# A change to a kernel

A Trainium2 kernel in raw Bass. Each change is traced through the code before it is run; then its result is given, and at the end why.

## The inputs

From the reference program:

~~~python
D_MODEL = 1024
BATCH = 1
SEQ = 512
DEPTH = 1
CHUNK = 64
Q_BLOCK = 128
HEAD_DIM = 64
N_HEADS_SPARSE = 8
N_HEADS_SB = 8
W_SPARSE = N_HEADS_SPARSE * HEAD_DIM
W_SB = N_HEADS_SB * HEAD_DIM
N_IDX_HEADS = 8
IDX_DIM = 64
INDEX_TOPK = 256
N_BUCKETS = 32
MAX_DISTANCE = 128
D_FF = -(-8 * D_MODEL // (3 * 256)) * 256
RMS_EPS = 1e-6
IN_SIZES = (W_SPARSE, W_SPARSE, W_SPARSE,
            N_IDX_HEADS * IDX_DIM, IDX_DIM, N_IDX_HEADS,
            W_SB, W_SB, W_SB,
            D_MODEL, D_MODEL)
IN_WIDTH = sum(IN_SIZES)
kernel_name = 'hybrid_dsa_stickbreaking_block'
_drawn_inputs = setup_inputs
def setup_inputs(seed: int = 0) -> dict:
    key = jax.random.key(seed)
    ks = jax.random.split(key, 16)
    f32 = jnp.float32
    def w(k, shape, fan_in):
        return jax.random.normal(k, shape, f32) * fan_in ** -0.5
    def gain(k):
        return 1.0 + 0.05 * jax.random.normal(k, (DEPTH, D_MODEL), f32)
    return {
        'x': jax.random.normal(ks[0], (BATCH, SEQ, D_MODEL), f32),
        'w_in': w(ks[1], (DEPTH, D_MODEL, IN_WIDTH), D_MODEL),
        'w_branch_sparse': w(ks[2], (DEPTH, W_SPARSE, D_MODEL), W_SPARSE),
        'w_branch_sb': w(ks[3], (DEPTH, W_SB, D_MODEL), W_SB),
        'w_out': w(ks[4], (DEPTH, D_MODEL, D_MODEL), D_MODEL),
        'w_gate_up': w(ks[5], (DEPTH, D_MODEL, 2 * D_FF), D_MODEL),
        'w_down': w(ks[6], (DEPTH, D_FF, D_MODEL), D_FF),
        'g_pre_mix': gain(ks[7]),
        'g_post_mix': gain(ks[8]),
        'g_pre_ffn': gain(ks[9]),
        'g_post_ffn': gain(ks[10]),
        'rel_bias': 0.5 * jax.random.normal(ks[11], (N_BUCKETS, N_HEADS_SPARSE), f32),
    }
def setup_inputs(seed=0):
    import zlib
    import numpy as np
    out = dict(_drawn_inputs(seed))
    spreads = {}
    factors = {}
    for name, (base, spread) in spreads.items():
        noise = np.random.default_rng([zlib.crc32(name.encode()), seed]).standard_normal(out[name].shape)
        drawn = base * np.exp(spread * noise) if base else spread * noise
        out[name] = __import__('jax').numpy.asarray(drawn.astype(out[name].dtype))
    for name, factor in factors.items():
        out[name] = (out[name] * factor).astype(out[name].dtype)
    return out
~~~

## The kernel

This version passes the check below. Parts that the changes do not touch are left out, as marked.

~~~python
import math
from contextlib import ExitStack
import numpy as np
import concourse.bass as bass
from concourse import mybir
F32 = mybir.dt.float32
F32R = mybir.dt.float32r
ACT = mybir.ActivationFunctionType
ALU = mybir.AluOpType
P = 128
D, S = 1024, 512
KC = D // P
TB = S // P
HD = 64
HEADS = 8
PAIRS = HEADS // 2
CHUNK = 64
TOPK = min(256, S // 4)
FF = -(-8 * D // (3 * 256)) * 256
FC = FF // P
EPS = 1e-6
BUCKETS, MAX_DISTANCE = 32, 128
W = HEADS * HD
COL_QA, COL_KA, COL_VA, COL_QI = 0, W, 2 * W, 3 * W
# ... lines 25 to 29 left out
KW = HD + HEADS
T_QI = 0
# ... lines 32 to 35 left out
T_MIX = T_GA + KC
T_OUT = T_MIX + 2 * KC
T_UP = T_OUT + KC
T_DOWN = T_UP + 2 * FC
T_END = T_DOWN + FC
PACK = {4: 0, 3: 512, 1: 896, 2: 1024}
# ... lines 42 to 48 stand in the diff
    exact = half // 2
    n = abs(rel)
    if n >= exact:
        ratio = np.float32(np.log(np.float32(n) / np.float32(exact))) / np.float32(math.log(MAX_DISTANCE / exact))
        n = min(half - 1, exact + int(ratio * np.float32(half - exact)))
    return (half if rel > 0 else 0) + n
def bias_runs():
    runs = []
    for e in range(383):
        b = t5_bucket(e - 255)
        if runs and runs[-1][0] == b:
            runs[-1][2] = e + 1
        else:
            runs.append([b, e, e + 1])
    runs[-1][2] = 384
    return runs
def build(nc, x, w_in, w_branch_sparse, w_branch_sb, w_out, w_gate_up, w_down,
          g_pre_mix, g_post_mix, g_pre_ffn, g_post_ffn, rel_bias, out):
    ctx = ExitStack()
    def sem(name):
        return ctx.enter_context(nc.semaphore(name))
    top = [0]
    def sb(name, cols, dt=F32, rows=P):
        shape = [rows] + (list(cols) if isinstance(cols, (list, tuple)) else [cols])
        t = nc.alloc_sbuf_tensor_at(name, shape, dt, offset=base + top[0])
        top[0] += -(-int(np.prod(shape[1:])) * 4 // 32) * 32
        return t
    base = -(-nc.sbuf_base // 32) * 32
    h_hi, h_lo = sb("h_hi", [KC, S], F32R), sb("h_lo", [KC, S], F32R)
    raw = sb("raw", [4, 1024])
    w_hi, w_lo = sb("w_hi", [2, 1024], F32R), sb("w_lo", [2, 1024], F32R)
    ident = sb("ident", P)
# ... lines 81 to 89 stand in the diff
    w_tok = sb("w_tok", [TB, HEADS])
    far = sb("far", HEADS)
    row_max, neg_max, p_sum, p_inv = (sb(n, [2, TB]) for n in ("row_max", "neg_max", "p_sum", "p_inv"))
    rel_t = sb("rel_t", BUCKETS, rows=HEADS)
    f_bias = sb("f_bias", 384, rows=HEADS)
    zeros8 = sb("zeros8", 384, rows=HEADS)
# ... lines 96 to 110 left out
    x_in = sb("x_in", [TB, D])
    qi_hi, qi_lo = sb("qi_hi", [PAIRS, S], F32R), sb("qi_lo", [PAIRS, S], F32R)
    ki_hi, ki_lo = sb("ki_hi", S, F32R), sb("ki_lo", S, F32R)
    wi_t = sb("wi_t", S)
    end = max(end, top[0])
    top[0] = zone1 + 4 * (16 * S + TB * 1024)
    kw_raw = sb("kw_raw", [KC, KW])
# ... lines 118 to 130 stand in the diff
    x1 = sb("x1", [TB, D])
    top[0] -= 4 * TB * D
    sig_a, sig_b = sb("sig_a", [2, S]), sb("sig_b", [2, S])
    top[0] += 4 * (TB * D - 4 * S)
    end = max(end, top[0])
    ps = ctx.enter_context(nc.psum_tensor("ps", [P, 8, 512], F32))
    flat = ps[:, :, :].rearrange("p b n -> p (b n)")
    def bank(b, cols=512):
        return ps[:, b, 0:cols]
    Z = [2 * 512, 5 * 512]
    def z(s, a, b):
        return flat[:, Z[s] + a:Z[s] + b]
# ... lines 143 to 151 stand in the diff
    sq, va, sd, rs = ([sem(f"{n}{k}") for k in range(4)] for n in ("sq", "va", "sd", "rs"))
    xn, tr_done, hhi, hlo = sem("xn"), sem("tr_done"), sem("hhi"), sem("hlo")
    const, const_gp, const_ve, tri_in = sem("const"), sem("const_gp"), sem("const_ve"), sem("tri_in")
    kwhi, kwlo, kw_done, kihi, kilo, ki_dup, wi_done, wtok = (
        sem(n) for n in ("kwhi", "kwlo", "kw_done", "kihi", "kilo", "ki_dup", "wi_done", "wtok"))
    qihi = sem("qihi")
    iz, irelu, iacc = sem("iz"), sem("irelu"), sem("iacc")
    tk_max, tk_rep, mask_done = sem("tk_max"), sem("tk_rep"), sem("mask_done")
    v_done, va_out, vb_out = sem("v_done"), sem("va_out"), sem("vb_out")
    passed = sem("passed")
    qkhi, qklo, vhi, vlo = sem("qkhi"), sem("qklo"), sem("vhi"), sem("vlo")
    zdone, soft, s_ok, ahi, alo, cdone, edone, odone, ohi, olo = (
        sem(n) for n in ("zdone", "soft", "s_ok", "ahi", "alo", "cdone", "edone", "odone", "ohi", "olo"))
    bmask, logits, negmax, pexp, pinv, pnorm, ptr, pthi, ptlo = (
        sem(n) for n in ("bmask", "logits", "negmax", "pexp", "pinv", "pnorm", "ptr", "pthi", "ptlo"))
    sig, gated, mixed, mhi, mlo = (sem(n) for n in ("sig", "gated", "mixed", "mhi", "mlo"))
    kdone, ynorm, x1_dve, x1_pool = sem("kdone"), sem("ynorm"), sem("x1_dve"), sem("x1_pool")
    summed, wsb_in, y_scaled = sem("summed"), sem("wsb_in"), sem("y_scaled")
    silu_done, act_done, dhi, dlo = sem("silu_done"), sem("act_done"), sem("dhi"), sem("dlo")
    x1_in, rows_in, y_done, stored = sem("x1_in"), sem("rows_in"), [sem("y_done0"), sem("y_done1")], sem("stored")
    out_rows = out[0].rearrange("(t p) d -> p t d", p=P)
    x_rows = x[0].rearrange("(t p) d -> p t d", p=P)
    win = w_in[0].rearrange("(c p) n -> p c n", p=P)
# ... lines 175 to 177 left out
    wo = w_out[0].rearrange("(c p) n -> p c n", p=P)
    wd = w_down[0].rearrange("(c p) n -> p c n", p=P)
    block = ctx.enter_context(nc.Block())
    def at(i, n=1):
# ... lines 182 to 191 stand in the diff
                sp.wait_ge(wlo, (d - 1) * 2)
            if not isinstance(d, int) or d >= 1:
                sp.wait_ge(raw_in, d * 32)
            if first:
                first(d, j)
            for u in range(2):
                dst, s = src(raw[:, at((d % 2) * 2 + u), :], j, u)
                sp.dma_start(dst, s).then_inc(raw_in, 16)
        def cols(w, first, step_j, step_u):
            def src(dst, j, u):
                return dst.rearrange("p o (c n) -> p (o c) n", c=KC), w[:, :, at(first + j * step_j + u * step_u, P)]
            return src
# ... lines 204 to 210 stand in the diff
        pair(1, 1, cols(win, COL_QI, 2 * P, P))
        loop(T_QKB, PAIRS, cols(win, COL_QB, P, W))
        sp.wait_ge(f_out, 1)
        sp.dma_start(f_dram, f_bias[:, :]).then_inc(f_out, 16)
        sp.wait_ge(f_out, 17)
        sp.dma_start(f_copies, f_dram.unsqueeze(1).to_broadcast([HEADS, P, 384])).then_inc(f_out, 16)
        def v_rows(dst, j, u):
            d2 = dst.rearrange("p o (s n) -> p (o s) n", s=2)
            rows = w_in[0][at((2 * j + u) * P, P), :]
# ... lines 220 to 223 left out
        sp.wait_ge(f_out, 33)
        pair(T_GA // 2, 0, cols(win, COL_GA, 2 * P, P))
        def toeplitz_rows(j):
            for h in range(2):
                sp.wait_ge(bmask, j * 2 + (h + 1))
# ... lines 229 to 238 left out
        def branch_sb(d, j):
            for u in range(2):
                d2 = raw[:, at((d % 2) * 2 + u), :].rearrange("p o (c n) -> p (o c) n", c=KC)
                sp.dma_start(d2[:, 4:8, :], wbr[1][:, :, at((2 * j + u) * P, P)]).then_inc(wsb_in, 16)
            sp.wait_ge(wsb_in, j * 32 + 32)
# ... lines 244 to 246 left out
        pair(T_OUT // 2 - 1, KC // 2 - 1, branch, branch_sb)
        def rows(w):
            def src(dst, j, u):
                return dst.rearrange("p o n -> p (o n)"), w[at((2 * j + u) * P, P), :]
            return src
        loop(T_OUT, KC // 2, rows(w_out[0]))
        sp.wait_ge(mlo, 2 + KC)
        for t in range(TB):
# ... lines 255 to 264 stand in the diff
    def _(pe):
        mm = nc.tensor.matmul
        def weights(t):
            pe.wait_ge(whi, t + 1)
            pe.wait_ge(wlo, t + 1)
        def chunk_mms(acc, slot, c, first, last, a_hi_, a_lo_):
            whi_c = w_hi[:, slot, c * P:(c + 1) * P]
            wlo_c = w_lo[:, slot, c * P:(c + 1) * P]
            mm(acc, whi_c, a_hi_, start=first, stop=False)
            mm(acc, whi_c, a_lo_, start=False, stop=False)
            return mm(acc, wlo_c, a_hi_, start=False, stop=last)
# ... lines 276 to 281 stand in the diff
            if not isinstance(e, int) or e >= 2:
                pe.wait_ge(acc_free, e - 1)
            proj_part(acc, slot, 0, KC).then_inc(tile_done, 1)
        def token_block(t, slot, act_hi_, act_lo_, first, last):
            for p, (a, w) in enumerate(((act_hi_, w_hi), (act_hi_, w_lo), (act_lo_, w_hi))):
                for n in range(2):
                    ins = mm(bank(2 * t + n), a[:, t * P:(t + 1) * P], w[:, slot, n * 512:(n + 1) * 512],
                             start=first and p == 0, stop=last and p == 2)
            return ins
        def token_tile(slot, act_hi_, act_lo_, first, last, order=range(TB), before=None, signal=None):
# ... lines 292 to 298 left out
        def last_tiles(end, acts):
            weights(end - 2)
            for i, (u, t) in enumerate(((0, 0), (0, 1), (0, 2), (1, 0), (1, 1), (1, 2), (0, 3), (1, 3))):
                if i == 3:
                    weights(end - 1)
                ins = token_block(t, u, *acts[u], False, u == 1)
                if t == TB - 1:
# ... lines 306 to 335 stand in the diff
            ins = mm(ps[:, 7, t * HEADS:(t + 1) * HEADS], wi_t[HD:KW, t * P:(t + 1) * P],
                     ident[HD:KW, HD:KW], start=True, stop=True)
        ins.then_inc(wi_done, 1)
        for h in range(HEADS):
            j, r, s = h // 2, HD * (h % 2), h % 2
            if s == 0:
                pe.wait_ge(acc_free, j + 1)
            if h == 0:
                pe.wait_ge(kilo, 1)
            if h == 1:
                pe.wait_ge(ki_dup, 1)
# ... lines 347 to 349 left out
            for b in (3, 2, 1):
                n = (b + 1) * P
                dst = z(s, PACK[b + 1], PACK[b + 1] + n)
                for p, (q, k) in enumerate(((qi_hi, ki_hi), (qi_hi, ki_lo), (qi_lo, ki_hi))):
                    ins = mm(dst, q[r:r + HD, j, b * P:(b + 1) * P], k[r:r + HD, 0:n],
                             start=p == 0, stop=p == 2)
            ins.then_inc(iz, 1)
# ... lines 357 to 367 stand in the diff
            r = HD * h
            if h == 0:
                pe.wait_ge(qkhi, 2 * j + 2)
                pe.wait_ge(qklo, 2 * j + 2)
# ... lines 372 to 381 left out
        def sb_sums(j, h):
            pe.wait_ge(alo, j * 4 + (2 * h + 1))
            for k in range(TB):
                a = PACK[TB - k]
                for k2 in range(k, TB):
                    n, a2 = (TB - k2) * P, PACK[TB - k2]
                    o = a + (k2 - k) * P
                    for part in (a_hi, a_lo):
                        ins = mm(z(h, o, o + n), (neg_tri if k2 == k else neg_ones)[:, :],
                                 part[:, h, a2:a2 + n], start=False, stop=True, skip_group_check=True)
            ins.then_inc(cdone, 1)
# ... lines 393 to 399 left out
        def pair_tiles(g):
            t, e = T_QKA + g * 2, 3 * PAIRS + g * 2
            def part(u, c0, c1):
                if c0 == 0:
                    weights(t + u)
                    pe.wait_ge(acc_free, e + (u - 1))
                ins = proj_part(bank(u), u, c0, c1)
                if c1 == KC:
                    ins.then_inc(tile_done, 1)
# ... lines 409 to 415 left out
        def sb_iteration(j):
            tile = pair_tiles(j + 1)
            sb_scores(j, 0)
            tile(0, 0, 4)
# ... lines 420 to 427 stand in the diff
            sb_sums(j, 1)
        tile, tile2 = pair_tiles(0), pair_tiles(1)
        pe.wait_ge(va_out, 1)
        tile(0, 0, 6)
# ... lines 432 to 445 left out
        def sp_scores(j, h):
            r = HD * h
            if h == 0:
                pe.wait_ge(qkhi, 2 * (PAIRS + j) + 2)
                pe.wait_ge(qklo, 2 * (PAIRS + j) + 2)
                pe.wait_ge(olo, HEADS + 1)
# ... lines 452 to 458 left out
        def sp_turn(j, h):
            pe.wait_ge(pnorm, 2 * j + h + 1)
            pe.wait_ge(olo, 2 * PAIRS + 2 * j + h + 2)
            for k in range(TB):
                for b in range(k, TB):
                    o, a = PACK[TB - k] + (b - k) * P, PACK[b + 1] + k * P
                    ins = nc.tensor.transpose(z(1, o, o + P), e_buf[:, h, a:a + P], ident[:, :])
            ins.then_inc(ptr, 1)
        def sp_attend(j, h):
            if h == 0:
                pe.wait_ge(vhi, j + (PAIRS + 1))
                pe.wait_ge(vlo, j + (PAIRS + 1))
            pe.wait_ge(ptlo, j * 2 + (h + 1))
# ... lines 472 to 488 stand in the diff
        sp_scores(0, 0)
        sp_iteration(0, True, False)
        with pe.Fori(1, PAIRS - 1) as j:
            sp_iteration(j, False, False)
# ... lines 493 to 497 left out
        def branch_pair(j, first):
            for u in range(2):
                weights(T_MIX + 4 * j + 2 + u)
                pe.wait_ge(mixed, 2 * j + u + 1)
                if first and u == 0:
# ... lines 503 to 505 left out
                    pe.wait_ge(olo, 2 + 2 * HEADS)
                    branch(j, u, 3, 4).then_inc(tile_done, 1)
                else:
                    branch(j, u, 0, 8).then_inc(tile_done, 1)
        def gates(j):
            for u in range(2):
                weights(T_MIX + 4 * j + u)
                pe.wait_ge(sig, 4 * j + (u - 1))
                proj_part(bank(u), u, 0, KC).then_inc(tile_done, 1)
# ... lines 515 to 523 left out
        for c in range(KC - 2):
            pe.wait_ge(mlo, 2 + c + 1)
            weights(T_OUT + c)
            token_tile(c % 2, m_hi[:, c, :], m_lo[:, c, :], c == 0, False,
                       order=(2, 0, 1, 3) if c == 0 else range(TB),
# ... lines 529 to 547 stand in the diff
            pe.wait_ge(dhi, c + 1)
            pe.wait_ge(dlo, c + 1)
        def down(c, u, first):
            ready(c)
            token_tile(u, d_hi[:, u, :], d_lo[:, u, :], first, False).then_inc(tile_done, 1)
# ... lines 553 to 557 left out
        pe.wait_ge(dhi, FC)
        pe.wait_ge(dlo, FC)
        last_tiles(T_END, [(d_hi[:, u, :], d_lo[:, u, :]) for u in range(2)])
    @block.scalar
    def _(sc):
        run = nc.scalar.activation
        def split(d, u):
            sc.wait_ge(raw_in, d * 32 + 32)
            if not isinstance(d, int) or d >= 1:
                sc.wait_ge(tile_done, d * 2 + (u - 1))
            run(w_hi[:, at(u), :], raw[:, at((d % 2) * 2 + u), :], ACT.Copy).then_inc(whi, 1)
        def read_out(t, u, slot, scale):
            sc.wait_ge(tile_done, t + 1)
            run(proj[:, at(slot), :], ps[:, at(u), :], ACT.Copy, scale=scale).then_inc(acc_free, 1)
        def split_qk(g):
            sc.wait_ge(acc_free, g * 2 + (PAIRS + 2))
            if not isinstance(g, int) or g >= 1:
                sc.wait_ge(zdone, g * 2)
            run(q_hi[:, :].unsqueeze(1), proj[:, at(g * 2), :], ACT.Copy).then_inc(qkhi, 1)
            run(k_hi[:, :].unsqueeze(1), proj[:, at(g * 2 + 1), :], ACT.Copy).then_inc(qkhi, 1)
        def split_v(g):
            sc.wait_ge(vb_out, TB)
            if not isinstance(g, int) or g >= 1:
                sc.wait_ge(odone, g * 2)
            run(v_hi[:, :, :], v_tok[:, :, at((g * P + W) % (2 * W), P)], ACT.Copy).then_inc(vhi, 1)
        def square(k, t, src, dst):
            run(dst, src, ACT.Square, accum_out=sumsq[:, k * TB + t:k * TB + t + 1]).then_inc(sq[k], 1)
        def root(k, t):
# ... lines 586 to 611 stand in the diff
        for h in range(HEADS):
            s = h % 2
            sc.wait_ge(iz, h + 1)
            if h >= 2:
                sc.wait_ge(iacc, h - 1)
            run(relu_buf[:, s, 0:PACK[1]], z(s, 0, PACK[1]), ACT.Relu, scale=HD ** -0.5)
            run(relu_buf[:, s, PACK[2]:TRI], z(s, PACK[2], TRI), ACT.Relu, scale=HD ** -0.5).then_inc(irelu, 1)
# ... lines 619 to 625 left out
        for t in range(TB):
            sc.wait_ge(*((v_done, t + 1) if t < TB - 1 else (tile_done, T_V + KC)))
            run(v_tok[:, t, 0:W], bank(2 * t), ACT.Copy).then_inc(va_out, 1)
# ... lines 629 to 634 left out
        def out_hi(i, chunk, h, b):
            r = HD * h
            sc.wait_ge(odone, i + 1)
            run(o_hi[r:r + HD, at(chunk), :], ps[r:r + HD, b:b + 1, :], ACT.Copy).then_inc(ohi, 1)
        def softplus_parts(j, h, steps):
            e = e_buf[:, h, :]
            for i in steps:
                if i == 0:
                    sc.wait_ge(zdone, j * 2 + (h + 1))
                    ins = run(e, z(h, 0, TRI), ACT.Abs)
                else:
                    sc.wait_ge(soft, j * 6 + (3 * h + i))
                    ins = run(e, e, ACT.Exp, scale=-1.0) if i == 1 else run(e, e, ACT.Ln, bias=1.0)
                ins.then_inc(soft, 1)
        def breaks(j, h):
            sc.wait_ge(cdone, j * 2 + (h + 1))
            run(e_buf[:, h, :], z(h, 0, TRI), ACT.Exp).then_inc(edone, 1)
# ... lines 652 to 674 left out
        def softmax(j, h):
            sc.wait_ge(negmax, j * 2 + (h + 1))
# ... lines 677 to 680 left out
        def turned_hi(j, h):
            sc.wait_ge(ptr, j * 2 + (h + 1))
            run(a_hi[:, h, :], z(1, 0, TRI), ACT.Copy).then_inc(pthi, 1)
# ... lines 684 to 713 left out
        def gates(j):
            for u in range(2):
                sc.wait_ge(mlo, j * 2 + (u + 1))
                run(sig_a[:, at(u), :], proj[:, at(j * 2 + u), :], ACT.Sigmoid,
                    scale=HD ** 0.5 if u == 0 else 1.0).then_inc(sig, 1)
            for u in range(2):
                sc.wait_ge(tile_done, j * 4 + (T_MIX + u + 1))
                run(sig_b[:, u, :], bank(u), ACT.Sigmoid).then_inc(sig, 1)
        sc.wait_ge(acc_free, 7 * PAIRS)
# ... lines 723 to 730 left out
        for c in range(KC - 2):
            split((T_OUT + c + 2) // 2, c % 2)
        def square_sum(k, t, end_tile, blocks):
            if t < TB - 1:
                sc.wait_ge(kdone, blocks + t + 1)
            else:
                sc.wait_ge(tile_done, end_tile)
# ... lines 738 to 756 stand in the diff
        def up(j):
            for u in range(2):
                split(j * 2 + (T_UP // 2 + u + 1), 0)
                sc.wait_ge(act_done, j * 2 + (u + 1))
                run(silu[:, u, :], bank(2 * u), ACT.Silu).then_inc(silu_done, 1)
                split(j * 2 + (T_UP // 2 + u + 1), 1)
        with sc.Fori(0, FC // 2 - 1) as j:
# ... lines 764 to 767 left out
        with sc.Fori(0, FC // 2 - 1) as j:
            for u in range(2):
                split(j + (T_DOWN // 2 + 1), u)
                round_act(j * 2 + (u + 2), u)
        nc.scalar.preload_act_table(ACT.Sqrt)
        for t in range(TB):
            square_sum(3, t, T_END, TB - 1)
# ... lines 775 to 780 stand in the diff
                                compare_op=ALU.not_equal, fill=1.0).then_inc(const, 1)
        nc.gpsimd.memset(zeros8[:, :], 0.0).then_inc(const_gp, 1)
        nc.gpsimd.memset(tri_f[:, :], -1.0).then_inc(const_gp, 1)
# ... lines 784 to 793 stand in the diff
        def split_qk(g):
            for i, (lo, hi) in enumerate(((q_lo, q_hi), (k_lo, k_hi))):
                gp.wait_ge(qkhi, g * 2 + (i + 1))
                nc.gpsimd.tensor_tensor(lo[:, :].unsqueeze(1), proj[:, at(g * 2 + i), :], hi[:, :].unsqueeze(1), sub).then_inc(qklo, 1)
        def split_v(g):
            gp.wait_ge(vhi, g + 1)
            nc.gpsimd.tensor_tensor(v_lo[:, :, :], v_tok[:, :, at((g * P + W) % (2 * W), P)], v_hi[:, :, :], sub).then_inc(vlo, 1)
        def bias_and_mask(j, h):
            gp.wait_ge(toep_in[h], j * 16 + 16)
            gp.wait_ge(logits, j * 2 + (h + 1))
            for b in (3, 2, 0, 1):
# ... lines 805 to 807 left out
                ins = nc.gpsimd.tensor_tensor(bias_mask[:, a + near:a + end_], score[:, a + near:a + end_],
                                              toeplitz[:, h, skip:2 * P], ALU.add)
                if near:
                    nc.gpsimd.tensor_tensor(bias_mask[:, a:a + near], score[:, a:a + near],
                                            far[:, at(j * 2 + h)].to_broadcast([P, near]), ALU.add)
            ins.then_inc(bmask, 1)
        gp.sem_inc(bmask, 2)
        split(0, 0)
# ... lines 816 to 821 stand in the diff
        split_qk(0)
        for c in range(KC):
            split((T_V + c + 2) // 2, c % 2)
        split_v(0)
        split(T_QKA // 2 + 1, 0)
        split(T_QKA // 2 + 1, 1)
# ... lines 828 to 835 left out
        gp.wait_ge(mask_done, 1)
# ... lines 837 to 845 left out
        with gp.Fori(0, PAIRS - 1) as j:
            sp_iteration(j, False)
        sp_iteration(PAIRS - 1, True)
        with gp.Fori(T_MIX // 2 + 2, T_UP // 2) as d:
            for u in range(2):
                split(d, u)
        def residual(k, t, done):
# ... lines 853 to 864 stand in the diff
        stt, tt, ts = nc.vector.scalar_tensor_tensor, nc.vector.tensor_tensor, nc.vector.tensor_scalar
        sub = ALU.subtract
        def variance(k, t):
            i = slice(k * TB + t, k * TB + t + 1)
            ve.wait_ge(sq[k], t + 1)
            ts(var[:, i], sumsq[:, i], 1.0 / D, EPS, ALU.mult, ALU.add).then_inc(va[k], 1)
# ... lines 871 to 893 stand in the diff
        nc.vector.tensor_copy(neg_tri[:, :], tri_f[:, :]).then_inc(const_ve, 1)
        nc.vector.memset(ones_f[:, :], -1.0).then_inc(const_ve, 1)
        ve.wait_ge(const, 1)
# ... lines 897 to 909 stand in the diff
        nc.vector.tensor_copy(w_tok[:, :, :].rearrange("p t h -> p (t h)"), ps[:, 7, 0:TB * HEADS]).then_inc(wtok, 1)
        ve.wait_ge(wtok, 1)
        for h in range(HEADS):
            ve.wait_ge(irelu, h + 1)
            for b in (3, 2, 1):
                a, n = PACK[b + 1], (b + 1) * P
                src, w = relu_buf[:, h % 2, a:a + n], w_tok[:, b, h:h + 1]
# ... lines 917 to 923 left out
        ve.wait_ge(iacc, HEADS)
# ... lines 925 to 927 left out
        with ve.Fori(0, TOPK // 8) as r:
            ve.wait_ge(tk_rep, r * 3 + 3)
            ve.sem_inc(passed, 1)
# ... lines 931 to 934 left out
            ve.sem_inc(passed, 1)
# ... lines 936 to 946 left out
        for t in range(TB):
            ve.wait_ge(*((v_done, t + 1) if t < TB - 1 else (tile_done, T_V + KC)))
            nc.vector.tensor_copy(v_tok[:, t, W:2 * W], bank(2 * t + 1)).then_inc(vb_out, 1)
        def split_e(n, h):
            nc.vector.tensor_copy(a_hi[:, h, :], e_buf[:, h, :]).then_inc(ahi, 1)
            ve.wait_ge(ahi, n + 1)
            tt(a_lo[:, h, :], e_buf[:, h, :], a_hi[:, h, :], sub).then_inc(alo, 1)
        def rest_out(n, chunk, h, b):
            r = HD * h
            ve.wait_ge(ohi, n + 1)
            tt(o_lo[r:r + HD, at(chunk), :], ps[r:r + HD, b:b + 1, :], o_hi[r:r + HD, at(chunk), :], sub).then_inc(olo, 1)
        def softplus(j, h, between=None):
            ve.wait_ge(soft, j * 6 + (3 * h + 3))
            stt(e_buf[:, h, :], z(h, 0, TRI), 0.0, e_buf[:, h, :], ALU.max, ALU.add).then_inc(s_ok, 1)
# ... lines 961 to 977 left out
        def logits_and_max(j, h):
            ve.wait_ge(zdone, j * 2 + (HEADS + h + 1))
            ve.wait_ge(bmask, j * 2 + (h + 3))
            ve.sem_inc(passed, 1)
# ... lines 982 to 987 left out
            ts(neg_max[:, h, :], row_max[:, h, :], -1.0, None, ALU.mult).then_inc(negmax, 1)
# ... lines 989 to 996 left out
        def turned_lo(j, h):
            ve.wait_ge(pthi, j * 2 + (h + 1))
            tt(a_lo[:, h, :], z(1, 0, TRI), a_hi[:, h, :], sub).then_inc(ptlo, 1)
# ... lines 1000 to 1019 left out
        with ve.Fori(0, KC // 2) as j:
            for u in range(2):
                ve.wait_ge(sig, j * 4 + (u + 3))
                ve.wait_ge(tile_done, j * 4 + (T_MIX + u + 3))
                tt(sig_a[:, u, :], sig_a[:, u, :], bank(4 * u + 2), ALU.mult).then_inc(gated, 1)
                tt(sig_b[:, u, :], sig_b[:, u, :], bank(4 * u + 3), ALU.mult).then_inc(mixed, 1)
                ve.wait_ge(gated, j * 2 + (u + 1))
                ve.wait_ge(mixed, j * 2 + (u + 3))
                tt(sig_a[:, u, :], sig_a[:, u, :], sig_b[:, u, :], ALU.add).then_inc(summed, 1)
                ve.wait_ge(summed, j * 2 + (u + 1))
                nc.vector.tensor_copy(m_hi[:, at(j * 2 + u), :], sig_a[:, at(u), :]).then_inc(mhi, 1)
                ve.wait_ge(mhi, j * 2 + (u + 1))
                tt(m_lo[:, at(j * 2 + u), :], sig_a[:, at(u), :], m_hi[:, at(j * 2 + u), :], sub).then_inc(mlo, 1)
        def scale_sum(k, norm, t, gain):
# ... lines 1034 to 1053 stand in the diff
                ve.wait_ge(tile_done, j * 4 + (T_UP + 2 * u + 2))
                tt(act[:, at(j * 2 + u), :], silu[:, at(u), :], ps[:, 2 * u + 1:2 * u + 2, :], ALU.mult).then_inc(act_done, 1)
        def rest_act(j):
            for u in range(2):
                ve.wait_ge(dhi, j * 2 + (u + 1))
                tt(d_lo[:, at(u), :], act[:, at(j * 2 + u), :], d_hi[:, at(u), :], sub).then_inc(dlo, 1)
        with ve.Fori(0, FC // 2 - 1) as j:
            up(j)
        rest_act(0)
        up(FC // 2 - 1)
        with ve.Fori(1, FC // 2) as j:
# ... lines 1065 to 1071 stand in the diff
def kernel(**inputs):
    import concourse.bacc as bacc
    from concourse.bass_utils import run_bass_kernel_spmd
    nc = bacc.Bacc("TRN2", target_bir_lowering=False, num_devices=1)
# ... lines 1076 to 1083 left out
~~~

## The check

Each version is built for the chip and then run in the instruction-level simulator with its race detector on. The run must end, and the outputs must be finite and agree with the reference within bounds. A version can fail by a data race, a semaphore race, a deadlock, NaN or inf, wrong values, a read of memory that it has not written, or a refusal by the build. The simulator fills memory that was never written with NaN and refuses most reads of bytes that still belong to an earlier tile.

## Change 1, to the kernel above

~~~diff
--- before.py
+++ after.py
@@ -42,7 +42,6 @@
 TRI = 1280
 REPLACED = -3.4e38
 OUTSIDE = -3.0e38
-FIRST_TURN = (2, 0, 1, 3, 4, 5, 6, 7)
 MASKED = -1.0e30
 def t5_bucket(rel):
     half = BUCKETS // 2
@@ -81,9 +80,6 @@
     big_ident = sb("big_ident", P, F32R)
     neg_tri = sb("neg_tri", P, F32R)
     neg_ones = sb("neg_ones", P, F32R)
-    g_cols = sb("g_cols", 2 * KC)
-    g_pre_col, g_ffn_col = g_cols[:, 0:KC], g_cols[:, KC:2 * KC]
-    gains = sb("gains", P, rows=2 * KC)
     rel_in_rows = sb("rel_in_rows", HEADS, rows=BUCKETS)
     sumsq, var, std, rstd = (sb(n, 4 * TB) for n in ("sumsq", "var", "std", "rstd"))
     max8 = sb("max8", [3, 8])
@@ -118,13 +114,14 @@
     kw_hi, kw_lo = sb("kw_hi", [KC, KW], F32R), sb("kw_lo", [KC, KW], F32R)
     relu_buf = sb("relu_buf", [2, TRI])
     x_square = sb("x_square", D)
+    g_in, one_row = sb("g_in", D, rows=1), sb("one_row", P, rows=1)
     tri_f, ones_f = sb("tri_f", P), sb("ones_f", P)
     top[0] = zone1
     act = sb("act", [FC, S])
     d_hi, d_lo = sb("d_hi", [2, S], F32R), sb("d_lo", [2, S], F32R)
     silu = sb("silu", [2, S])
     y_buf = sb("y_buf", [TB, D])
-    g_mix_row, g_out_row = sb("g_mix_row", D), sb("g_out_row", D)
+    g_mix_row, g_out_row, g_ffn_row = sb("g_mix_row", D), sb("g_out_row", D), sb("g_ffn_row", D)
     assert top[0] <= zone2
     top[0] = zone2
     m_hi, m_lo = sb("m_hi", [KC, S], F32R), sb("m_lo", [KC, S], F32R)
@@ -143,9 +140,9 @@
     f_dram = nc.dram_tensor("f_dram", (HEADS, 384), F32, kind="Internal").ap()
     f_copies = nc.dram_tensor("f_copies", (HEADS, P, 384), F32, kind="Internal").ap()
     x_in_got = [sem(f"x_in_got{t}") for t in range(TB)]
-    small_in = sem("small_in")
+    small_in, first_in = sem("small_in"), sem("first_in")
     kw_in, far_in, f_out = sem("kw_in"), sem("far_in"), sem("f_out")
-    small_turned, small_kept = sem("small_turned"), sem("small_kept")
+    small_turned, small_kept, gain_spread = sem("small_turned"), sem("small_kept"), sem("gain_spread")
     toep_in = [sem("toep_in0"), sem("toep_in1")]
     raw_in, whi, wlo, tile_done = sem("raw_in"), sem("whi"), sem("wlo"), sem("tile_done")
     acc_free = sem("acc_free")
@@ -182,10 +179,9 @@
         return bass.ds(i, n)
     @block.sync
     def _(sp):
-        sp.dma_start(gains[0:KC, :], g_pre_mix[0].rearrange("(c p) -> c p", p=P)).then_inc(small_in, 16)
-        sp.dma_start(gains[KC:2 * KC, :], g_pre_ffn[0].rearrange("(c p) -> c p", p=P)).then_inc(small_in, 16)
         sp.dma_start(rel_in_rows[:, :], rel_bias).then_inc(small_in, 16)
-        for t in range(TB):
+        sp.dma_start(g_in[:, :], g_pre_mix).then_inc(small_in, 16)
+        for t in range(2):
             sp.dma_start(x_in[:, t, :], x_rows[:, t, :]).then_inc(x_in_got[t], 16)
         def pair(d, j, src, first=None):
             if not isinstance(d, int) or d >= 2:
@@ -204,7 +200,12 @@
         def loop(first_tile, n, src):
             with sp.Fori(0, n) as j:
                 pair(j + first_tile // 2, j, src)
-        pair(0, 0, cols(win, COL_QI, 2 * P, P))
+        first_pair = cols(win, COL_QI, 0, P)
+        sp.dma_start(*first_pair(raw[:, 0:1, :], 0, 0)).then_inc(first_in, 16)
+        for t in range(2, TB):
+            sp.dma_start(x_in[:, t, :], x_rows[:, t, :]).then_inc(x_in_got[t], 16)
+        sp.sem_inc(raw_in, 16)
+        sp.dma_start(*first_pair(raw[:, 1:2, :], 0, 1)).then_inc(raw_in, 16)
         sp.dma_start(kw_raw[:, :, :], win[:, :, COL_KI:COL_KI + KW]).then_inc(kw_in, 16)
         far_bucket = t5_bucket(-MAX_DISTANCE - 1)
         sp.dma_start(far[:, :], rel_bias[far_bucket:far_bucket + 1, :].partition_broadcast(P)).then_inc(far_in, 16)
@@ -255,10 +256,11 @@
             sp.dma_start(x1[:, t, :], x_rows[:, t, :]).then_inc(x1_in, 16)
         sp.dma_start(g_mix_row[:, :], g_post_mix[0:1, :].partition_broadcast(P)).then_inc(rows_in, 16)
         sp.dma_start(g_out_row[:, :], g_post_ffn[0:1, :].partition_broadcast(P)).then_inc(rows_in, 16)
+        sp.dma_start(g_ffn_row[:, :], g_pre_ffn[0:1, :].partition_broadcast(P)).then_inc(rows_in, 16)
         loop(T_UP, FC, cols(wup, 0, P, FF))
         loop(T_DOWN, FC // 2, rows(w_down[0]))
         for t in range(TB):
-            sp.wait_ge(*((y_done[0], t + 1) if t < TB - 1 else (y_done[1], 1)))
+            sp.wait_ge(y_done[t % 2], t // 2 + 1)
             sp.dma_start(out_rows[:, t, :], x1[:, t, :]).then_inc(stored, 16)
         sp.wait_ge(stored, 16 * TB)
     @block.tensor
@@ -276,6 +278,11 @@
         def proj_part(acc, slot, c0, c1):
             for c in range(c0, c1):
                 ins = chunk_mms(acc, slot, c, c == 0, c == KC - 1, h_hi[:, c, :], h_lo[:, c, :])
+            return ins
+        def proj_blocks(slot, t0, t1):
+            for c in range(KC):
+                ins = chunk_mms(bank(slot)[:, t0 * P:t1 * P], slot, c, c == 0, c == KC - 1,
+                                h_hi[:, c, t0 * P:t1 * P], h_lo[:, c, t0 * P:t1 * P])
             return ins
         def proj_tile(t, e, slot, acc):
             weights(t)
@@ -306,30 +313,42 @@
                     ins.then_inc(tile_done, 1)
                 elif u == 1:
                     ins.then_inc(kdone, 1)
-        def turn(k, src, order):
-            for t in range(TB):
-                pe.wait_ge(xn, k * TB + t + 1)
-                for c in order:
-                    ins = nc.tensor.transpose(ps[:, c, t * P:(t + 1) * P], src[:, t, c * P:(c + 1) * P], ident[:, :])
-                    if t == TB - 1:
-                        ins.then_inc(tr_done, 1)
-        pe.wait_ge(const, 1)
-        pe.wait_ge(small_in, 48)
-        mm(ps[:, 7, 0:2 * KC], gains[:, :], ident[0:2 * KC, 0:2 * KC], start=True, stop=True)
-        mm(ps[0:HEADS, 7, 2 * KC:2 * KC + BUCKETS], rel_in_rows[:, :], ident[0:BUCKETS, 0:BUCKETS],
+        def turn(k, t, src):
+            pe.wait_ge(xn, k * TB + t + 1)
+            for c in range(KC):
+                ins = nc.tensor.transpose(bank(2 * t + c // 4)[:, c % 4 * P:(c % 4 + 1) * P],
+                                          src[:, t, c * P:(c + 1) * P], ident[:, :])
+            ins.then_inc(tr_done, 1)
+        def first_tiles(k, t, src, parts):
+            turn(k, 0, src)
+            turn(k, 1, src)
+            for i, (t0, t1) in enumerate(parts):
+                for u in range(2):
+                    if i == 0:
+                        weights(t + u)
+                    pe.wait_ge(hlo, k * TB + t1)
+                    ins = proj_blocks(u, t0, t1)
+                    if i == 0:
+                        turn(k, 2 + u, src)
+                    if t1 == TB:
+                        ins.then_inc(tile_done, 1)
+        pe.wait_ge(const, 2)
+        pe.wait_ge(small_in, 32)
+        for n in range(2):
+            mm(bank(6 + n), one_row[:, :], g_in[:, n * 512:(n + 1) * 512], start=True, stop=True)
+        mm(ps[0:HEADS, 5, 0:BUCKETS], rel_in_rows[:, :], ident[0:BUCKETS, 0:BUCKETS],
            start=True, stop=True).then_inc(small_turned, 1)
-        pe.wait_ge(small_kept, 2)
-        turn(0, x_in, FIRST_TURN)
+        pe.wait_ge(small_kept, 1)
+        first_tiles(0, T_QI, x_in, ((0, 2), (2, 4)))
         pe.wait_ge(kwhi, 1)
         pe.wait_ge(kwlo, 1)
-        for i, c in enumerate(FIRST_TURN):
-            pe.wait_ge(hlo, i + 1)
+        for c in range(KC):
             acc = ps[0:KW, 2, :]
-            mm(acc, kw_hi[:, c, :], h_hi[:, c, :], start=i == 0, stop=False)
+            mm(acc, kw_hi[:, c, :], h_hi[:, c, :], start=c == 0, stop=False)
             mm(acc, kw_hi[:, c, :], h_lo[:, c, :], start=False, stop=False)
-            ins = mm(acc, kw_lo[:, c, :], h_hi[:, c, :], start=False, stop=i == KC - 1)
+            ins = mm(acc, kw_lo[:, c, :], h_hi[:, c, :], start=False, stop=c == KC - 1)
         ins.then_inc(kw_done, 1)
-        for t in range(PAIRS):
+        for t in range(2, PAIRS):
             proj_tile(T_QI + t, t, t % 2, bank(t % 2))
         pe.wait_ge(kihi, 2)
         for t in range(TB):
@@ -357,11 +376,14 @@
         with pe.Fori(0, PAIRS) as j:
             for u in range(2):
                 proj_tile(T_QKB + 2 * j + u, PAIRS + 2 * j + u, u, bank(u))
-        pe.wait_ge(acc_free, PAIRS + 2 * PAIRS)
+        def v_banks(i):
+            if i == TB - 1:
+                pe.wait_ge(acc_free, PAIRS + 2 * PAIRS)
         pe.wait_ge(irelu, HEADS)
         for c in range(KC):
             weights(T_V + c)
             ins = token_tile(c % 2, h_hi[:, c, :], h_lo[:, c, :], c == 0, c == KC - 1,
+                             order=(1, 2, 3, 0) if c == 0 else range(TB), before=v_banks if c == 0 else None,
                              signal=v_done if c == KC - 1 else None)
             ins.then_inc(tile_done, 1)
         def sb_scores(j, h):
@@ -420,8 +442,8 @@
             sb_attend(j - 1, 1)
             tile(0, 4, 7)
             sb_scores(j, 1)
+            sb_sums(j, 0)
             tile(0, 7, 8)
-            sb_sums(j, 0)
             tile(1, 0, 6)
             sb_attend(j, 0)
             tile(1, 6, 8)
@@ -472,17 +494,17 @@
             attend(1, h)
         def sp_iteration(j, first, last):
             tile = pair_tiles(j + (PAIRS + 1))
-            tile(0, 0, 4)
+            tile(0, 0, 5)
             if first:
                 sb_attend(PAIRS - 1, 1)
             else:
                 sp_attend(j - 1, 1)
-            tile(0, 4, 8)
+            tile(0, 5, 8)
             sp_scores(j, 1)
             sp_turn(j, 0)
-            tile(1, 0, 4)
+            tile(1, 0, 5)
             sp_attend(j, 0)
-            tile(1, 4, 8)
+            tile(1, 5, 8)
             if not last:
                 sp_scores(j + 1, 0)
             sp_turn(j, 1)
@@ -529,19 +551,17 @@
                        before=out_banks if c == 0 else None).then_inc(tile_done, 1)
         pe.wait_ge(mlo, 2 + KC)
         last_tiles(T_OUT + KC, [(m_hi[:, c, :], m_lo[:, c, :]) for c in (KC - 2, KC - 1)])
-        pe.wait_ge(ynorm, TB)
-        turn(1, y_buf, range(KC))
-        with pe.Fori(0, FC // 2) as j:
-            for u in range(2):
+        first_tiles(1, T_UP, y_buf, ((0, 2), (2, 3), (3, 4)))
+        def up(j, us):
+            for u in us:
                 for g in range(2):
                     weights(T_UP + 4 * j + 2 * u + g)
                     if g == 0:
                         pe.wait_ge(act_done, 2 * j + u + 1)
-                    for c in range(KC):
-                        if u == 0 and g == 0:
-                            pe.wait_ge(hlo, KC + c + 1)
-                        ins = proj_part(bank(2 * u + g), g, c, c + 1)
-                    ins.then_inc(tile_done, 1)
+                    proj_part(bank(2 * u + g), g, 0, KC).then_inc(tile_done, 1)
+        up(0, (1,))
+        with pe.Fori(1, FC // 2) as j:
+            up(j, (0, 1))
         pe.wait_ge(act_done, 2 + FC)
         def ready(c):
             weights(c + T_DOWN)
@@ -586,26 +606,36 @@
             i = slice(k * TB + t, k * TB + t + 1)
             sc.wait_ge(va[k], t + 1)
             run(std[:, i], var[:, i], ACT.Sqrt).then_inc(sd[k], 1)
-        def round_turned(k, gain, order):
-            for i, c in enumerate(order):
-                sc.wait_ge(tr_done, k * KC + i + 1)
-                run(h_hi[:, c, :], bank(c), ACT.Copy, scale=gain[:, c:c + 1]).then_inc(hhi, 1)
-        for t in range(TB):
+        def block_banks(t):
+            return flat[:, 2 * t * 512:(2 * t + 2) * 512].rearrange("p (c n) -> p c n", n=P)
+        def round_turned(k, t):
+            sc.wait_ge(tr_done, k * TB + t + 1)
+            run(h_hi[:, :, t * P:(t + 1) * P], block_banks(t), ACT.Copy).then_inc(hhi, 1)
+        def square_x(t):
             sc.wait_ge(x_in_got[t], 16)
             if t:
                 sc.wait_ge(sq[0], t)
             square(0, t, x_in[:, t, :], x_square[:, :])
             root(0, t)
-        split(0, 0)
+        nc.scalar.preload_act_table(ACT.Sqrt)
+        square_x(0)
+        square_x(1)
+        sc.wait_ge(first_in, 16)
+        run(w_hi[:, 0, :], raw[:, 0, :], ACT.Copy).then_inc(whi, 1)
+        square_x(2)
+        round_turned(0, 0)
+        square_x(3)
+        round_turned(0, 1)
         split(0, 1)
+        round_turned(0, 2)
+        round_turned(0, 3)
         sc.wait_ge(kw_in, 16)
         run(kw_hi[:, :, :], kw_raw[:, :, :], ACT.Copy).then_inc(kwhi, 1)
-        sc.wait_ge(small_kept, 2)
-        round_turned(0, g_pre_col, FIRST_TURN)
-        sc.wait_ge(kw_done, 1)
-        run(ki_hi[0:HD, :], ps[0:HD, 2, :], ACT.Copy).then_inc(kihi, 1)
-        run(wi_t[HD:KW, :], ps[HD:KW, 2, :], ACT.Copy, scale=float(HEADS) ** -0.5).then_inc(kihi, 1)
         for t in range(PAIRS):
+            if t == 2:
+                sc.wait_ge(kw_done, 1)
+                run(ki_hi[0:HD, :], ps[0:HD, 2, :], ACT.Copy).then_inc(kihi, 1)
+                run(wi_t[HD:KW, :], ps[HD:KW, 2, :], ACT.Copy, scale=float(HEADS) ** -0.5).then_inc(kihi, 1)
             split((t + 2) // 2, t % 2)
             sc.wait_ge(tile_done, t + 1)
             run(qi_hi[:, t, :], bank(t % 2), ACT.Copy).then_inc(qihi, 1)
@@ -738,19 +768,24 @@
             square(k, t, ps[:, 2 * t:2 * t + 2, :].rearrange("p b n -> p (b n)"), y_buf[:, t, :])
             root(k, t)
         def square_x1(t):
-            sc.wait_ge(x1_dve if t == TB - 1 else x1_pool, 1 if t == TB - 1 else t + 1)
+            sc.wait_ge((x1_pool, x1_dve)[t % 2], t // 2 + 1)
             square(2, t, x1[:, t, :], y_buf[:, t, :])
             root(2, t)
         nc.scalar.preload_act_table(ACT.Sqrt)
-        square_sum(1, 0, T_OUT + KC, 0)
-        for t in range(1, TB):
+        for t in range(TB):
+            if t == TB - 1:
+                split(T_UP // 2, 0)
             square_sum(1, t, T_OUT + KC, 0)
-            square_x1(t - 1)
-        square_x1(TB - 1)
+        square_x1(0)
+        square_x1(1)
+        split(T_UP // 2, 1)
+        round_turned(1, 0)
+        square_x1(2)
+        round_turned(1, 1)
+        square_x1(3)
         nc.scalar.preload_act_table(ACT.Silu)
-        split(T_UP // 2, 0)
-        split(T_UP // 2, 1)
-        round_turned(1, g_ffn_col, range(KC))
+        round_turned(1, 2)
+        round_turned(1, 3)
         def round_act(c, u):
             sc.wait_ge(act_done, c + 3)
             run(d_hi[:, at(u), :], act[:, at(c), :], ACT.Copy).then_inc(dhi, 1)
@@ -775,6 +810,7 @@
     @block.gpsimd
     def _(gp):
         sub = ALU.subtract
+        nc.gpsimd.memset(one_row[:, :], 1.0).then_inc(const, 1)
         nc.gpsimd.memset(ident[:, :], 0.0).then_inc(const_gp, 1)
         gp.wait_ge(const_gp, 1)
         nc.gpsimd.affine_select(ident[:, :], ident[:, :], pattern=[[-1, P]], base=0, channel_multiplier=1,
@@ -784,10 +820,6 @@
         gp.wait_ge(const_gp, 3)
         nc.gpsimd.affine_select(tri_f[:, :], tri_f[:, :], pattern=[[-1, P]], base=0, channel_multiplier=1,
                                 compare_op=ALU.is_ge, fill=0.0).then_inc(tri_in, 1)
-        gp.wait_ge(small_kept, 2)
-        for b, first, last in bias_runs():
-            ins = nc.gpsimd.tensor_scalar(f_bias[:, first:last], zeros8[:, first:last], rel_t[:, b:b + 1], None, ALU.add)
-        ins.then_inc(f_out, 1)
         def split(d, u):
             gp.wait_ge(whi, d * 2 + (u + 1))
             nc.gpsimd.tensor_tensor(w_lo[:, at(u), :], raw[:, at((d % 2) * 2 + u), :], w_hi[:, at(u), :], sub).then_inc(wlo, 1)
@@ -816,6 +848,10 @@
         split(0, 1)
         for t in range(PAIRS):
             split((t + 2) // 2, t % 2)
+        gp.wait_ge(small_kept, 1)
+        for b, first, last in bias_runs():
+            ins = nc.gpsimd.tensor_scalar(f_bias[:, first:last], zeros8[:, first:last], rel_t[:, b:b + 1], None, ALU.add)
+        ins.then_inc(f_out, 1)
         with gp.Fori(T_QKB // 2 + 1, T_V // 2 + 1) as d:
             for u in range(2):
                 split(d, u)
@@ -853,12 +889,12 @@
             gp.wait_ge(ynorm, k * TB + t + 1)
             nc.gpsimd.tensor_tensor(x1[:, t, :], x1[:, t, :], y_buf[:, t, :], ALU.add).then_inc(done, 1)
         gp.wait_ge(x1_in, 16 * TB)
-        for t in range(TB - 1):
+        for t in (0, 2):
             residual(0, t, x1_pool)
         with gp.Fori(T_UP // 2, T_END // 2) as d:
             for u in range(2):
                 split(d, u)
-        for t in range(TB - 1):
+        for t in (0, 2):
             residual(1, t, y_done[0])
     @block.vector
     def _(ve):
@@ -871,23 +907,25 @@
             ve.wait_ge(sd[k], t + 1)
             nc.vector.reciprocal(rstd[:, i], std[:, i]).then_inc(rs[k], 1)
             ve.wait_ge(rs[k], t + 1)
-        def scale_rows(k, t, dst, src, done):
+        def scale_rows(k, t, dst, src, gain):
             variance(k, t)
-            ts(dst, src, rstd[:, k * TB + t:k * TB + t + 1], None, ALU.mult).then_inc(done, 1)
-        def rest_turned(k, gain, order):
-            for i, c in enumerate(order):
-                ve.wait_ge(hhi, k * KC + i + 1)
-                stt(h_lo[:, c, :], bank(c), gain[:, c:c + 1], h_hi[:, c, :], ALU.mult, sub).then_inc(hlo, 1)
+            stt(dst, src, rstd[:, k * TB + t:k * TB + t + 1], gain, ALU.mult, ALU.mult).then_inc(xn, 1)
+        def rest_turned(k, t):
+            ve.wait_ge(hhi, k * TB + t + 1)
+            tt(h_lo[:, :, t * P:(t + 1) * P], flat[:, 2 * t * 512:(2 * t + 2) * 512].rearrange("p (c n) -> p c n", n=P),
+               h_hi[:, :, t * P:(t + 1) * P], sub).then_inc(hlo, 1)
         ve.sem_inc(olo, 2)
         ve.sem_inc(logits, 1)
         ve.sem_inc(mixed, 2)
         ve.sem_inc(mlo, 2)
         ve.sem_inc(act_done, 2)
         ve.wait_ge(small_turned, 1)
-        nc.vector.tensor_copy(g_cols[:, :], ps[:, 7, 0:2 * KC]).then_inc(small_kept, 1)
-        nc.vector.tensor_copy(rel_t[:, :], ps[0:HEADS, 7, 2 * KC:2 * KC + BUCKETS]).then_inc(small_kept, 1)
+        nc.vector.tensor_copy(rel_t[:, :], ps[0:HEADS, 5, 0:BUCKETS]).then_inc(small_kept, 1)
         for t in range(TB):
-            scale_rows(0, t, x_in[:, t, :], x_in[:, t, :], xn)
+            scale_rows(0, t, x_in[:, t, :], x_in[:, t, :], flat[:, 6 * 512:8 * 512])
+            if t:
+                rest_turned(0, t - 1)
+        rest_turned(0, TB - 1)
         ve.wait_ge(kwhi, 1)
         tt(kw_lo[:, :, :], kw_raw[:, :, :], kw_hi[:, :, :], sub).then_inc(kwlo, 1)
         ve.wait_ge(tri_in, 1)
@@ -897,13 +935,13 @@
         ts(big_ident[:, :], ident[:, :], -MASKED, None, ALU.mult).then_inc(const_ve, 1)
         ve.wait_ge(const_ve, 2)
         nc.vector.tensor_copy(neg_ones[:, :], ones_f[:, :]).then_inc(const_ve, 1)
-        rest_turned(0, g_pre_col, FIRST_TURN)
-        ve.wait_ge(kihi, 2)
-        tt(ki_lo[0:HD, :], ps[0:HD, 2, :], ki_hi[0:HD, :], sub).then_inc(kilo, 1)
-        ve.wait_ge(kilo, 1)
-        nc.vector.tensor_copy(ki_hi[HD:P, :], ki_hi[0:HD, :])
-        nc.vector.tensor_copy(ki_lo[HD:P, :], ki_lo[0:HD, :]).then_inc(ki_dup, 1)
         for t in range(PAIRS):
+            if t == 2:
+                ve.wait_ge(kihi, 2)
+                tt(ki_lo[0:HD, :], ps[0:HD, 2, :], ki_hi[0:HD, :], sub).then_inc(kilo, 1)
+                ve.wait_ge(kilo, 1)
+                nc.vector.tensor_copy(ki_hi[HD:P, :], ki_hi[0:HD, :])
+                nc.vector.tensor_copy(ki_lo[HD:P, :], ki_lo[0:HD, :]).then_inc(ki_dup, 1)
             ve.wait_ge(qihi, t + 1)
             tt(qi_lo[:, t, :], bank(t % 2), qi_hi[:, t, :], sub).then_inc(acc_free, 1)
         ve.wait_ge(wi_done, 1)
@@ -1034,20 +1072,26 @@
             variance(norm, t)
             stt(y_buf[:, t, :], ps[:, 2 * t:2 * t + 2, :].rearrange("p b n -> p (b n)"),
                 rstd[:, norm * TB + t:norm * TB + t + 1], gain[:, :], ALU.mult, ALU.mult).then_inc(ynorm, 1)
-        def residual(k, done):
-            t = TB - 1
+        def residual(k, t, done):
             ve.wait_ge(ynorm, k * TB + t + 1)
             tt(x1[:, t, :], x1[:, t, :], y_buf[:, t, :], ALU.add).then_inc(done, 1)
         ve.wait_ge(x1_in, 16 * TB)
-        ve.wait_ge(rows_in, 32)
-        scale_sum(0, 1, 0, g_mix_row)
-        for t in range(1, TB):
+        ve.wait_ge(rows_in, 48)
+        for t in range(3):
             scale_sum(0, 1, t, g_mix_row)
-            if t == TB - 1:
-                residual(0, x1_dve)
-            scale_rows(2, t - 1, y_buf[:, t - 1, :], x1[:, t - 1, :], xn)
-        scale_rows(2, TB - 1, y_buf[:, TB - 1, :], x1[:, TB - 1, :], xn)
-        rest_turned(1, g_ffn_col, range(KC))
+        residual(0, 1, x1_dve)
+        def norm_x1(t):
+            scale_rows(2, t, y_buf[:, t, :], x1[:, t, :], g_ffn_row[:, :])
+        norm_x1(0)
+        norm_x1(1)
+        scale_sum(0, 1, 3, g_mix_row)
+        rest_turned(1, 0)
+        rest_turned(1, 1)
+        residual(0, 3, x1_dve)
+        norm_x1(2)
+        norm_x1(3)
+        rest_turned(1, 2)
+        rest_turned(1, 3)
         def up(j):
             for u in range(2):
                 ve.wait_ge(silu_done, j * 2 + (u + 1))
@@ -1065,7 +1109,8 @@
             rest_act(j)
         for t in range(TB):
             scale_sum(1, 3, t, g_out_row)
-        residual(1, y_done[1])
+            if t % 2:
+                residual(1, t, y_done[1])
     ctx.close()
 _INS = ["x", "w_in", "w_branch_sparse", "w_branch_sb", "w_out", "w_gate_up", "w_down",
         "g_pre_mix", "g_post_mix", "g_pre_ffn", "g_post_ffn", "rel_bias"]
~~~

### Trace

1. The hunks in order.
 - `FIRST_TURN` goes.
 - `g_cols` and `gains` go.
 - `g_in`, `one_row` (one partition) and `g_ffn_row` (4096 bytes) arrive.
 - Semaphores `first_in` and `gain_spread` arrive.
 - SP: `small_in` now counts two DMAs. The first weight slot signals `first_in`, and `raw_in` receives 16 by hand. The `y_done` wait alternates with `t % 2`.
 - PE: `proj_blocks`, `turn` per token block, `first_tiles`, a gain broadcast into banks 6 and 7, `rel_in_rows` turned into bank 5, an `up` split, a token order for V, and moved tile parts in the attention loops.
 - ACT: `round_turned` per token block, `square_x1` alternating on `x1_pool` and `x1_dve`, and an interleaved order.
 - Pool: the `one_row` memset on `const`, `f_bias` later, residuals only for 0 and 2.
 - VE: `scale_rows` with a gain operand, `rest_turned` per block, residuals for 1 and 3.

2. Start-up counts. `small_in` receives 16 + 16 = 32 and PE waits 32. `const` receives 1 from the `one_row` memset and 1 from the `affine_select`, and PE waits 2. VE still has `ve.wait_ge(const, 1)` before reading `ident`. Can the memset alone satisfy it? VE has already passed `ve.wait_ge(small_turned, 1)`, which PE raises only after `pe.wait_ge(const, 2)`, so `ident` is complete.

3. First weights. ACT waits `first_in` 16 and writes `w_hi[:, 0, :]`, giving `whi` 1; Pool's `split(0, 0)` waits `whi` 1. `split(0, 1)` waits `raw_in` 32, which needs both the hand increment and the DMA's full 16. `pair(1, ...)` waits `raw_in` 32 as well. Nothing passes on a partial count.

4. Gain broadcast. `mm(bank(6 + n), one_row[:, :], g_in[...])` has K=1, M=128, N=512, one bank per matmul. Both operands are F32 and written first (DMA, memset). Row p of banks 6 and 7 equals the gain. `small_turned` sits on a later PE matmul, and the Trainium skill (tensor engine page) says matmuls complete in program order, so VE sees both banks ready.

5. Use of that gain. The new helper is `def scale_rows(k, t, dst, src, gain):`, whose body is `ts(dst, src, rstd[:, k * TB + t:k * TB + t + 1], gain, ALU.mult, ALU.mult).then_inc(xn, 1)`. What is `ts`? The line at the head of the block reads `stt, tt, ts = nc.vector.scalar_tensor_tensor, nc.vector.tensor_tensor, nc.vector.tensor_scalar`. So this is `tensor_scalar`, called as destination, source, scalar 1, scalar 2, op 0, op 1. `ts(var[:, i], sumsq[:, i], 1.0 / D, EPS, ALU.mult, ALU.add)` confirms that order.
 The fourth argument at k=0 is `flat[:, 6 * 512:8 * 512]`, shape [128, 1024]; at k=2 it is `g_ffn_row[:, :]`, again [128, 1024]. Each lands in the second-scalar place.

6. Is a 1024-wide scalar legal? The Trainium skill's VectorE page says that a scalar operand is either an immediate or a [P, 1] operand read per partition. A gain varying along the free dimension needs a second tensor stream. `scale_sum` does exactly that with `stt(..., rstd[...], gain[:, :], ALU.mult, ALU.mult)`. So `scale_rows` hands `tensor_scalar` an operand that it cannot encode. All four calls at k=0 and all four at k=2 do this. If the builder took only the first column, x would be multiplied by `g[0]` in every column. With gains of spread 0.05 per column that would give wrong values instead. Either way the instruction cannot compute `x * rstd * g`.

7. First turn. Token block t goes to banks 2t and 2t+1. `turn(0, 2)` overwrites bank 5, whose `rel_t` data was read before `small_kept` 1. `turn(0, 3)` overwrites banks 6 and 7 only after `xn` 4, the last reader of the gain. `proj_blocks(0, 0, 2)` waits `hlo` 2, so banks 0 to 3 have been read by ACT (through `hhi`) and by VE. The second part starts a new group in bank u at columns 256 to 511. The group in columns 0 to 255 is complete over all eight chunks, and clearing bits leaves its data. That closes.

8. `kw` accumulation in bank 2 follows the `hlo` 4 wait. ACT at t=2 waits `kw_done`, which PE raises before tile 2. VE has computed `kw_lo` before its t loop. For tile 2 PE needs `acc_free` 1, which VE gives at t=0 after `qihi` 1. No cycle.

9. Second norm. VE does `scale_sum` 0, 1, 2, then `residual(0, 1)` and `norm_x1(0)`. ACT does `square_x1(0)` after `x1_pool` 1, with Pool waiting `ynorm` 1. `square_x1(1)` needs `x1_dve` 1, already raised. `rest_turned(1, 0)` waits `hhi` 5, and ACT's `round_turned(1, 0)` waits `tr_done` 5, from `xn` 5. `square_x1(2)` waits `x1_pool` 2, with Pool on `ynorm` 3. `square_x1(3)` waits `x1_dve` 2, and VE reaches it after `hhi` 6. PE's `turn(1, 2)` waits `xn` 7 and `turn(1, 3)` waits `xn` 8, after `scale_sum` t=3 has read banks 6 and 7. The parts wait `hlo` 6, 7, 8. No cycle here.

10. Feed-forward. `first_tiles(1, ...)` signals tiles `T_UP` and `T_UP + 1` in order; `up(0, (1,))` adds the next two, and the loop from 1 covers the rest. ACT's `split` waits `tile_done` `T_UP + 1` before replacing slot 0, and the last part of u=0 raises it.

11. Output. Pool raises `y_done[0]` for t = 0, 2 and VE raises `y_done[1]` for t = 1, 3. SP waits 1, 1, 2, 2, which matches.

12. Space. Zone 1 now holds `act` 45056, `d_hi` and `d_lo` 8192, `silu` 4096, `y_buf` 16384 and three rows 12288: 86016 bytes. `zone2` is defined in left-out lines, so `assert top[0] <= zone2` stays undecided. The attention reorder and the V `before` hook also depend partly on left-out lines; the printed moves show no cycle.

13. Weighing. The semaphore and bank changes close where printed. The certain fault is the [128, 1024] operand in the scalar place of `tensor_scalar`, met as the instruction is built, on every schedule. Rejection during the build is the likeliest outcome. If the operand slipped through, wrong values would follow.

Verdict before the run: the build refuses it (chance of passing: 4 in 100).

### Result

The version deadlocked.

~~~text
DeadlockException: Deadlock detected!
simulate(): machine quiescent with 66 timeline(s) still parked — deadlock:
  core 0 I-3047: parked on SemWait { wait: SyncWait { sync_type: semaphore, id: 123, ant_name: Some("va0"), wait_mode: sem_ge_imm, wait_value: Some(3), wait_reg: None }, receive_overhead_ns: 8 }
  core 0 I-3971: parked on SemWait { wait: SyncWait { sync_type: semaphore, id: 115, ant_name: Some("whi"), wait_mode: sem_ge_imm, wait_value: Some(2), wait_reg: None }, receive_overhead_ns: 35 }
[cut]
~~~

## Trying a fix

The message parks one timeline on `va0` at 3 and another on `whi` at 2; the rest is cut. ACT runs `square_x(2)` before `round_turned(0, 0)`, and its `root(0, 2)` waits `va0` 3. VE meets `rest_turned(0, 0)` at t=1, awaiting `hhi` 1, before `variance(0, 2)`. Thus ACT's `split(0, 1)` never gives Pool `whi` 2. The line `if t:` set this off.

The second norm repeats the slip twice, despite step 9: `root(1, 3)` precedes `square_x1(0)`, yet VE needs `norm_x1(0)` before `scale_sum` 3; `square_x1(2)` precedes `round_turned(1, 1)`, yet VE needs `rest_turned(1, 1)` before `norm_x1(2)`. VE must follow ACT's order; reordering VE keeps ACT's interleaving. The operand of step 5 is no fault: the code calls `stt`.

~~~diff
--- before.py
+++ after.py
@@ -924,6 +924,7 @@
         for t in range(TB):
             scale_rows(0, t, x_in[:, t, :], x_in[:, t, :], flat[:, 6 * 512:8 * 512])
-            if t:
-                rest_turned(0, t - 1)
+            if t >= 2:
+                rest_turned(0, t - 2)
+        rest_turned(0, TB - 2)
         rest_turned(0, TB - 1)
         ve.wait_ge(kwhi, 1)
@@ -1083,11 +1084,11 @@
         def norm_x1(t):
             scale_rows(2, t, y_buf[:, t, :], x1[:, t, :], g_ffn_row[:, :])
+        scale_sum(0, 1, 3, g_mix_row)
         norm_x1(0)
         norm_x1(1)
-        scale_sum(0, 1, 3, g_mix_row)
         rest_turned(1, 0)
+        norm_x1(2)
         rest_turned(1, 1)
         residual(0, 3, x1_dve)
-        norm_x1(2)
         norm_x1(3)
         rest_turned(1, 2)
~~~

VE now supplies `va0` 3 before awaiting `hhi` 1, and `va0` 4 before `hhi` 2. In the second norm it supplies `va[1]` 4 before awaiting `sq[2]` 1, and `va[2]` 3 before `hhi` 6. Banks 6 and 7 are still read before `turn` overwrites them. No count or space total changes. The remaining risk is the move of `sb_sums(j, 0)` and the place of `g_ffn_row`, both beside left-out lines. Chance of passing: 80 in 100.

The patched version passed the check.

The first norm held a second cycle: VE met `rest_turned(0, 1)`, awaiting `hhi` 2, before `variance(0, 3)`, while ACT's `root(0, 3)` awaits `va0` 4 before `round_turned(0, 1)`. Of the four cycles the printed message shows only the first, by the waits on `va0` at 3 and `whi` at 2; the other three cycles are read from the printed order of the calls. The pass confirms that the four reordered waits clear; no hunk ran alone, and the patched version was not run on a chip. The patch cures the cycles. It gives up running `rest_turned(0, 0)` ahead of `scale_rows(0, 2)`, `rest_turned(0, 1)` ahead of `scale_rows(0, 3)`, `norm_x1(0)` and `norm_x1(1)` ahead of the last `scale_sum(0, 1, 3, g_mix_row)`, and `rest_turned(1, 1)` and `residual(0, 3, x1_dve)` ahead of `norm_x1(2)`. "VE must follow ACT's order" is too strong: moving ACT's calls would serve too. `gain_spread` stays unused and could go.

## Why change 1 failed

The rule comes from the code: each engine's stream blocks at its own waits. The Trainium skill on TensorE adds that the ScalarE and VectorE queues are strict FIFO. Before the change ACT finished every square and root of a norm before its first `round_turned`, VE scaled every block before its first `rest_turned`, and in the second norm `scale_sum` for t came before `scale_rows` for t - 1. A chip would hang too.

The trace in hindsight. Steps 5 and 6 misread the code. The line in `scale_rows` calls `stt`, not `ts`, so the wide gain is a second tensor input, as in `scale_sum`, and no scalar operand is 1024 wide. Step 13's "certain fault" and its forecast of a refusal fall with that: the version was built and then deadlocked in the simulator.

Step 7 took `hlo` 2 as reachable, and step 8 started too late. Listing ACT's calls from `square_x(0)` beside VE's loop over t, with `root` and `variance` written out, would have shown the first cycle.

Step 9's "No cycle here" is false. It started ACT at `square_x1(0)`, skipping `square_sum(1, 3, ...)` and its root, and it treated `square_x1(2)` as needing only `x1_pool` 2, forgetting `root(2, 2)`. Step 13's claim that the semaphore changes close falls with these. The assertion on `zone2`, which step 12 left undecided, held: the patched version, with the same space, passed.

To carry over. When a change reorders calls on in-order engines that wait on one another, expand every helper into its waits and walk the streams side by side. Check that each wait's increment precedes, on the engine that makes it, any wait that depends on the first.
